# A change to a kernel

A Trainium2 kernel in raw Bass. Each change is traced through the code before it is run; then its result is given, and at the end why.

## The inputs

From the reference program:

~~~python
D_MODEL = 1024
BATCH = 1
SEQ = 128
DEPTH = 1
DEC_BATCH = 1
DEC_SEQ = 512
PAST_LEN = 128
GRID_W = 64
RMS_EPS = 1e-6
DN_HEADS = 8
DN_DK = 128
DN_DV = 128
DN_WK = DN_HEADS * DN_DK
DN_WV = DN_HEADS * DN_DV
DN_CONV = 3
DN_CHUNK = 64
NA_HEADS = 8
NA_HD = 64
NA_W = NA_HEADS * NA_HD
NA_KR = 8
NA_KC = 16
NA_QCB = 16
NA_SLAB = 32
NA_NCB = GRID_W // NA_QCB
FFN_HIDDEN = -(-8 * D_MODEL // (3 * 256)) * 256
OFF_Z = 2 * DN_WK + DN_WV
OFF_BETA = OFF_Z + DN_WV
OFF_A = OFF_BETA + 2 * DN_HEADS
OFF_NA = OFF_A + 2 * DN_HEADS
OFF_GATE = OFF_NA + 3 * NA_W
N_IN = OFF_GATE + 2 * D_MODEL
kernel_name = 'hybrid_deltanet_natten_dit_step'
_drawn_inputs = setup_inputs
def setup_inputs(seed: int = 0) -> dict:
    key = jax.random.key(seed)
    ks = jax.random.split(key, 26)
    f32 = jnp.float32
    D = D_MODEL
    def nrm(k, shape, s):
        return jax.random.normal(k, shape, f32) * s
    dt = jnp.exp(jax.random.uniform(ks[13], (DEPTH, 2, DN_HEADS), f32, math.log(1e-3), math.log(1e-1)))
    return {
        'x_prompt': nrm(ks[0], (BATCH, SEQ, D), 1.0),
        'x_sample': nrm(ks[1], (DEC_BATCH, DEC_SEQ, D), 1.0),
        'c': nrm(ks[2], (DEC_BATCH, D), 1.0),
        'cache_na_k': nrm(ks[3], (DEC_BATCH, DEPTH, PAST_LEN, NA_HEADS, NA_HD), 1.0),
        'cache_na_v': nrm(ks[4], (DEC_BATCH, DEPTH, PAST_LEN, NA_HEADS, NA_HD), 1.0),
        'state_dn': nrm(ks[5], (DEC_BATCH, DEPTH, 2, DN_HEADS, DN_DK, DN_DV), DN_DK ** -0.5),
        'c_ctx': nrm(ks[6], (D,), 1.0),
        'w_ada': nrm(ks[7], (DEPTH, D, 6 * D), 0.5 * D ** -0.5),
        'b_ada': nrm(ks[8], (DEPTH, 6 * D), 0.02),
        'norm1_g': 1.0 + nrm(ks[9], (DEPTH, D), 0.02),
        'w_in': nrm(ks[10], (DEPTH, D, N_IN), D ** -0.5),
        'dn_conv': nrm(ks[11], (DEPTH, DN_CONV, 2 * DN_WK + DN_WV), DN_CONV ** -0.5),
        'dn_a_log': jnp.log(jax.random.uniform(ks[12], (DEPTH, 2, DN_HEADS), f32, 1.0, 16.0)),
        'dn_dt_bias': dt + jnp.log(-jnp.expm1(-dt)),
        'dn_norm_g': 1.0 + nrm(ks[14], (DEPTH, DN_DV), 0.02),
        'w_pa': nrm(ks[15], (DEPTH, DN_WV, D), DN_WV ** -0.5),
        'na_qnorm_g': 1.0 + nrm(ks[16], (DEPTH, NA_HD), 0.02),
        'na_knorm_g': 1.0 + nrm(ks[17], (DEPTH, NA_HD), 0.02),
        'na_rpb': nrm(ks[18], (DEPTH, NA_HEADS, 2 * NA_KR - 1, 2 * NA_KC - 1), 0.1),
        'w_pb': nrm(ks[19], (DEPTH, NA_W, D), NA_W ** -0.5),
        'w_out': nrm(ks[20], (DEPTH, D, D), D ** -0.5),
        'norm2_g': 1.0 + nrm(ks[21], (DEPTH, D), 0.02),
        'ffn_w1': nrm(ks[22], (DEPTH, D, FFN_HIDDEN), D ** -0.5),
        'ffn_w3': nrm(ks[23], (DEPTH, D, FFN_HIDDEN), D ** -0.5),
        'ffn_w2': nrm(ks[24], (DEPTH, FFN_HIDDEN, D), FFN_HIDDEN ** -0.5),
    }
def setup_inputs(seed=0):
    import zlib
    import numpy as np
    out = dict(_drawn_inputs(seed))
    spreads = {}
    factors = {'cache_na_k': 5.32,
     'cache_na_v': 3.913,
     'state_dn': 6.653,
     'dn_norm_g': 26.873,
     'na_qnorm_g': 8.0,
     'na_knorm_g': 8.21,
     'na_rpb': 64.0,
     'norm2_g': 8.0}
    for name, (base, spread) in spreads.items():
        noise = np.random.default_rng([zlib.crc32(name.encode()), seed]).standard_normal(out[name].shape)
        drawn = base * np.exp(spread * noise) if base else spread * noise
        out[name] = jnp.asarray(drawn.astype(out[name].dtype))
    for name, factor in factors.items():
        out[name] = (out[name] * factor).astype(out[name].dtype)
    return out
~~~

## The kernel

This version passes the check below. Parts that the changes do not touch are left out, as marked.

~~~python
from contextlib import ExitStack
import numpy as np
import concourse.bass as bass
from concourse import mybir
F32 = mybir.dt.float32
F32R = mybir.dt.float32r
ACT = mybir.ActivationFunctionType
ALU = mybir.AluOpType
AX = mybir.AxisListType
ds = bass.ds
P = 128
D = 1024
KD = D // P
# ... lines 14 to 16 left out
CT = LAT // P
# ... lines 18 to 38 left out
LE, GE, GT, LT, ID, ONE, EIGHT = range(7)
# ... lines 40 to 164 left out
def next_pair(at, j):
    p, i = j // NT, j % NT
    names = at.get(i, ())
# ... lines 168 to 268 left out
def build(nc, A):
    top = ExitStack()
    with top:
# ... lines 272 to 281 left out
        cols = sb("cols", [P, 160])
        mods = sb("mods", [P, 48, 2])
        gain1 = sb("gain1", [P, KD, 2])
        gain2 = sb("gain2", [P, KD, 2])
        epsc = sb("epsc", [P, 2])
        csT = sb("csT", [P, KD, 32])
# ... lines 288 to 292 left out
        ps = top.enter_context(nc.psum_tensor("ps", [P, 8, 512], F32))
        mid = top.enter_context(ExitStack())
        hT, h_big = sb_rounded("hT", [P, KD, TOK], mid)
        WE, WE_r = (t[:, 2:4, :].rearrange("p a c -> p (a c)")[:, 0:D].rearrange("p (k c) -> p k c", k=KD) for t in (naT, naT_r))
        stage = naT[:, 0, :]
        def wide_block(t):
            return t.rearrange("p a c -> p (a c)")[:, 0:KD * 4 * P].rearrange("p (k c) -> p k c", k=KD)
        IDN = sq_c[:, ID, :]
        SEL = lv_c[:, 2 * len(LEVELS), 0:2]
        ONES = sq_c[:, ONE, :]
# ... lines 303 to 309 stand in the diff
        ld_vec = sem("ld_vec")
        ld_x = [sem(f"ld_x{t}") for t in range(NT)]
        ld_wp = [[sem(f"ld_wp{i}{j}") for j in range(2)] for i in range(4)]
        ld_wa = [sem(f"ld_wa{j}") for j in range(2)]
# ... lines 314 to 325 left out
        h_done = sem("h_done")
# ... lines 327 to 330 left out
        ada_mm = sem("ada_mm")
        ada_row = sem("ada_row")
        ada_sel = sem("ada_sel")
        ada_out = sem("ada_out")
        gain_done = sem("gain_done")
# ... lines 336 to 339 left out
        ba_act = sem("ba_act")
# ... lines 341 to 433 left out
        WH = [WAH_r[:, (2 + i) * D:(3 + i) * D].rearrange("p (k c) -> p k c", k=KD) for i in range(2)]
# ... lines 435 to 438 left out
        xin = sb("xin", [P, NT, D], start)
# ... lines 440 to 445 left out
        alog = sb("alog", [P, 2 * H], start)
        dtb = sb("dtb", [P, 2 * H], start)
        wa_last = sb("wa_last", [P, KD, 4 * P], start)
        WP = [wide_block(oT[:, :, :]), WAf.rearrange("p (k c) -> p k c", k=KD), wide_block(whole), wa_last]
        xinf = xin[:, :, :].rearrange("p t c -> p (t c)")
        xn = xinf.rearrange("p (k c) -> p k c", k=KD)
        squares = sqx[:, :, :].rearrange("p j c -> p (j c)")[:, 0:D]
        arow0 = squares.rearrange("p (j c) -> p j c", j=2)
        diag = rstd[:, :].rearrange("p (t c) -> p t c", t=NT)
        OPENING_BIG = {"q": naT_r[:, :, :].rearrange("p a c -> p (a c)")[:, 0:D].rearrange("p (k c) -> p k c", k=KD),
                       "k": oT_r[:, :, :].rearrange("p a c -> p (a c)")[:, 4 * D:5 * D].rearrange("p (k c) -> p k c", k=KD),
# ... lines 457 to 494 left out
        S = sb("S", [P, 2, P], dn)
# ... lines 496 to 500 left out
        raws = sb("raws", [P, 3, TOK + 4], dn)
# ... lines 502 to 553 left out
        def both_kinds(bank):
            return ps[:, bank, 0:2 * P].rearrange("p (j c) -> p j c", j=2)
# ... lines 556 to 574 left out
        HT = TOK // 2
# ... lines 576 to 600 left out
        RAW = 2 * D
# ... lines 602 to 659 left out
        def _(e):
# ... lines 661 to 666 left out
            e.dma_start(rows[48:56, 0, :], A["norm1_g"][0].rearrange("(r c) -> r c", c=P)).then_inc(ld_vec, 16)
            e.dma_start(rows[56:64, 0, :], A["norm2_g"][0].rearrange("(r c) -> r c", c=P)).then_inc(ld_vec, 16)
            e.dma_start(rows[64:65, 0, :], A["dn_norm_g"]).then_inc(ld_vec, 16)
            e.dma_start(rows[65:73, 0, :], A["c"][0].rearrange("(r c) -> r c", c=P)).then_inc(ld_vec, 16)
# ... lines 671 to 686 stand in the diff
            e.dma_start(alog[:, :], A["dn_a_log"].rearrange("o d h -> o (d h)").partition_broadcast(P)).then_inc(ld_ba, 16)
            e.dma_start(dtb[:, :], A["dn_dt_bias"].rearrange("o d h -> o (d h)").partition_broadcast(P)).then_inc(ld_ba, 16)
# ... lines 689 to 695 stand in the diff
            e.wait_ge(x_out, 2 * NT)
            e.dma_start(x_dram[:, :, :], xs[:, :, :]).then_inc(st_x, 16)
            def decay_rows(h):
                e.dma_start(GCB[:, :, :], gc_dram.rearrange("(d h) c -> h d c", d=2)[ds(h, 1), :, :].rearrange("o d c -> (o d) c").partition_broadcast(P)).then_inc(ld_gc, 16)
            def strip_in(kind, h):
                e.wait_ge(strip[kind], h)
                e.dma_start(W[:, slot[kind], :, :], w_in[:, :, ds("qkv".index(kind) * D + h * P, P)]).then_inc(ld_w[kind], 16)
# ... lines 703 to 708 left out
            def opening(h, decays_of_next):
# ... lines 710 to 719 left out
                e.dma_start(WA, w_ada[:, :, ds((16 + h * 4) * P, 2 * P)]).then_inc(ld_wa[0], 16)
            def ada_second(h):
                e.wait_ge(pe_dn.sem, pe_dn.value(h, "ada half"))
                e.dma_start(WA, w_ada[:, :, ds((18 + h * 4) * P, 2 * P)]).then_inc(ld_wa[1], 16)
# ... lines 724 to 752 left out
            e.wait_ge(ada_sel, 4)
# ... lines 754 to 761 left out
            e.dma_start(rpb_dram[0:1, 32:32 + NA_H * RPB], A["na_rpb"][0].rearrange("h a b -> (h a b)").unsqueeze(0)).then_inc(rpb_pad, 16)
# ... lines 763 to 944 left out
        def _(e):
# ... lines 946 to 949 left out
            for t in range(NT):
                e.wait_ge(ld_x[t], 16)
                for j in range(2):
# ... lines 953 to 955 left out
                    for k in range(4):
                        m = e.transpose(ps[:, 1 + n % 4, k * P:(k + 1) * P], xin[:, t, (4 * j + k) * P:(4 * j + k + 1) * P], IDN)
                    m.then_inc(x_turned, 1)
            for t in range(NT):
                e.wait_ge(diag_done, t + 1)
                dst = ps[:, 5, t * P:(t + 1) * P] if t < CT else ps[:, 6, 0:P]
                m = e.matmul(dst, ONES, diag[:, t, :], start=True, stop=True, skip_group_check=True)
# ... lines 963 to 966 left out
            def ada_rows(bank, n, w, arrived, count):
                for k in range(KD):
                    if k < len(arrived) * 4 and k % 4 == 0:
                        e.wait_ge(arrived[k // 4], count)
                    j = k % 4
# ... lines 972 to 985 stand in the diff
                    for b, (a, n) in enumerate(HALVES):
                        m = e.matmul(ps[:, bank + b, 0:n], w[:, k, :], x[:, k, a:a + n], start=k == 0 and i == 0, stop=k == KD - 1 and i == 2, skip_group_check=True)
                return m
            def opening_mm(kind, k):
                if k == 0:
                    e.wait_ge(pro_lo, {"q": 1, "k": 3, "v": 4}[kind])
                m = dense(OPENING_BIG[kind], W_r[:, slot[kind], :, :], k, 2 if kind == "k" else 0)
                if k == KD - 1:
                    m.then_inc(strip[kind], 1)
            def logits_mm(k):
                if k == 0:
                    e.wait_ge(pro_lo, 2)
                for b, (a, n) in enumerate(HALVES):
                    e.matmul(ps[0:8 * H, 4 + b, 0:n], wbas[:, k, :, :].rearrange("p s c -> p (s c)"), h_big[:, k, a:a + n], start=k == 0, stop=False, skip_group_check=True)
                for b, (a, n) in enumerate(HALVES):
                    m = e.matmul(ps[0:4 * H, 4 + b, 0:n], wbas[:, k, 0, :], h_small[:, k, a:a + n], start=False, stop=k == KD - 1, skip_group_check=True)
                if k == KD - 1:
                    m.then_inc(ba_mm, 1)
# ... lines 1004 to 1028 stand in the diff
                if k == 1:
                    e.wait_ge(ba_T, 1)
                    for t in range(NT):
                        m = e.matmul(ps[:, 6, 64 + t * 32:96 + t * 32], baT[:, t * P:(t + 1) * P], lv_c[0:8 * H, 2 * len(LEVELS), :], start=True, stop=True, skip_group_check=True)
# ... lines 1033 to 1035 left out
            for n, (mat, d) in enumerate(((LE, 0), (GE, 1), (GT, 0), (LT, 1), (ONE, 0), (ONE, 1))):
                m = e.matmul(ps[:, 4, n * 40:(n + 1) * 40], sq_c[:, mat, :], gl[:, :, d * H:(d + 1) * H], start=True, stop=True, skip_group_check=True)
            m.then_inc(cum_mm, 1)
            for d, t in ((0, CT), (1, CT), *((d, t) for d in range(2) for t in range(CT))):
                dst = ps[:, (5, 7)[d], t * P:(t + 1) * P] if t < CT else ps[:, 6, (2 + d) * P:(3 + d) * P]
                m = e.matmul(dst, gl[:, t, d * H:d * H + 1].to_broadcast([P, P]), sq_c[:, LE + d, :], start=True, stop=True, skip_group_check=True)
# ... lines 1042 to 1044 left out
            for d in range(2):
                for t in range(NT):
                    dst = ps[32 * d:32 * d + H, t // CT, (t % CT) * P:(t % CT + 1) * P]
                    m = e.matmul(dst, sp[:, 3, t, d * H:(d + 1) * H], sq_c[:, LE + d, :], start=True, stop=True, skip_group_check=True)
            m.then_inc(gc_mm, 1)
            def norm_mm(i):
                w, t = i // NT, i % NT
                return e.matmul(ps[:, 6, i:i + 1], sqkq[:, t, w, :], sq_c[:, ONE, 0:1], start=True, stop=True, skip_group_check=True)
# ... lines 1053 to 1066 left out
            def head(h, part, odd=0):
# ... lines 1068 to 1109 left out
                for t in range(NT):
                    m = e.matmul(ps[:, 5 + t // 2, (t % 2) * 256:(t % 2) * 256 + 256], kq[:, t, 0, :], kq[:, t, :, :], start=True, stop=True, skip_group_check=True)
# ... lines 1112 to 1116 left out
                for w in range(2):
                    for t in range(NT):
# ... lines 1119 to 1121 left out
                        m = e.transpose(dst, src, IDN)
# ... lines 1123 to 1126 left out
                e.matmul(ps[:, 5, :], sq_c[:, EIGHT, :], V[:, 0:8, :].rearrange("p u c -> p (u c)"), start=True, stop=True, skip_group_check=True)
                m = e.matmul(ps[:, 6, 0:P], sq_c[:, EIGHT, :], V[:, 8:10, :].rearrange("p u c -> p (u c)"), start=True, stop=True, skip_group_check=True)
                pe_dn.done(m, "R")
                def wide(name, one, other):
                    for u in range(U):
                        g, r = 32 * (u % 4), u // 4 * P
                        m = e.matmul(ps[g:g + 32, 5, r:r + P], one[:, u, :], other[:, u, :], start=True, stop=True, skip_group_check=True)
                    pe_dn.done(m, f"{name} wide")
                def turn_wide(name):
                    for r in range(3):
                        m = e.transpose(ps[:, 6, r * P:(r + 1) * P], across[:, r, :], IDN)
                    pe_dn.done(m, name)
                for n in (3, 4, 5):
                    filler(fill, before[f"P{n}"])
                    wait(dve_dn, f"X{n - 1}")
# ... lines 1142 to 1156 left out
                pe_dn.done(ada_rows(4, 2 * P, WA, ld_wa[0:1], h * 16 + 16), "ada half")
                filler(fill, before["P6"])
                wait_apart(e, vec_out, (act_dn.sem, act_dn.value(h, "Y5")), (dve_dn.sem, dve_dn.value(h, "Y5")))
                for u in (t + d * NT for t in range(NT) for d in range(2)):
                    lo, hi, d = (0, 64, 0) if u < NT else (64, 0, 1)
                    c = (u % NT) * 64
                    m = e.matmul(ps[hi:hi + 64, 5 + d, c:c + 64], LNT[lo:lo + 64, u, hi:hi + 64], X64[lo:lo + 64, u % NT, :], start=True, stop=True, skip_group_check=True)
# ... lines 1164 to 1167 left out
                for u in (t + d * NT for t in range(NT) for d in range(2)):
                    lo, hi, d = (0, 64, 0) if u < NT else (64, 0, 1)
                    c = (u % NT) * 64
                    m = e.matmul(ps[lo:lo + 64, 2 + d, c:c + 64], P6c[hi:hi + 64, u % NT, :], XT[hi:hi + 64, u, hi:hi + 64], start=True, stop=True, skip_group_check=True)
# ... lines 1172 to 1177 left out
                for s in range(NT):
                    tile = ((CT, CT), (0, 3), (1, 2), (2, 1), (3, 0))[s]
                    if s:
                        for d in range(2):
                            if s > 1:
                                wait(dve_dn, f"S {s - 1} {'fb'[d]}")
                            for w in range(2):
                                m = e.matmul(ps[:, 2 + d, w * P:(w + 1) * P], kq[:, tile[d], w, :], S[:, d, :], start=True, stop=True, skip_group_check=True)
# ... lines 1186 to 1237 left out
                wait(dve_dn, "o normed")
# ... lines 1239 to 1381 left out
            for n in range(KD):
# ... lines 1383 to 1385 left out
                for k in range(KP):
                    if n == 0:
                        e.wait_ge(na_lo, k + 1)
                    for i, (w, x) in enumerate(((pb_big[:, n % 2, k, :], na_big[k]), (pb_big[:, n % 2, k, :], naT_r[:, k, :]), (pb_small[n % 4][:, k, :], na_big[k]))):
                        for b, (a, c) in enumerate(HALVES):
                            m = e.matmul(ps[:, 2 * (n % 2) + b, 0:c], w, x[:, a:a + c], start=k == 0 and i == 0, stop=k == KP - 1 and i == 2, skip_group_check=True)
# ... lines 1392 to 1402 left out
            def sums_of_squares(k):
                for b, (a, n) in enumerate(SEG):
                    m = e.matmul(ps[:, 6 + b, 0:n], ONES, sq2[:, k, a:a + n], start=k == 0, stop=k == 1, skip_group_check=True)
                return m
            def first_up():
# ... lines 1408 to 1412 left out
                for k in range(KD):
                    e.wait_ge(xg_lo_done, k + 1)
                    for s in range(2):
                        for n, (wp, xp) in enumerate(((0, 0), (0, 1), (1, 0))):
                            for b, (a, c) in enumerate(HALVES):
                                m = e.matmul(ps[:, UP_BANKS[0][s] + b, 0:c + 2 * b], w_first[wp][:, s, k, :], xg_part[xp][:, k, a:a + c + 2 * b],
                                             start=k == 0 and n == 0, stop=k == KD - 1 and n == 2, skip_group_check=True)
# ... lines 1420 to 1423 left out
            def plain_up(p):
                if p == 2:
                    wait(dve_ff, "t up")
                for k in range(KD):
# ... lines 1428 to 1432 left out
                    for s in range(2):
                        i = slot_of((("A11", "A21"), ("A12", "A22"))[k // 4][s])
                        for n, (w, xp) in enumerate(((w_big, 0), (w_big, 1), (w_small_r, 0))):
                            for b in range(2):
                                m = e.matmul(ps[:, UP_BANKS[p][s] + b, 0:HT], w[i][:, k % 4, :], operand(xp, k, b), start=k == 0 and n == 0, stop=k == KD - 1 and n == 2, skip_group_check=True)
# ... lines 1438 to 1440 left out
            def product(p, o, bank, start):
# ... lines 1442 to 1445 left out
                for k in range(KD // 2):
                    for n, (w, x) in enumerate(((w_big, x_part[0]), (w_big, x_part[1]), (w_small_r, x_part[0]))):
                        m = e.matmul(ps[:, bank, 0:HT], w[i][:, k, :], x[i][:, k, :], start=start and k == 0 and n == 0, stop=k == KD // 2 - 1 and n == 2, skip_group_check=True)
# ... lines 1449 to 1469 left out
            def down(q, g, s):
# ... lines 1471 to 1475 left out
                for k in range(KH):
                    if g == 0 and s == 0 and k in (0, KH - 1):
                        wait(dve_ff, f"lo {q * KH + (KH - 1 if k else KH - 2)}")
                    for n, (w, xp) in enumerate(((w_big_down[s][:, k, :], 0), (w_big_down[s][:, k, :], 1), (w_small_r[3 * s + k // 4][:, k % 4, :], 0))):
                        for b, (a, c) in enumerate(HALVES):
                            m = e.matmul(ps[:, DOWN_BANKS[s] + b, 0:c], w, a_part[xp][:, tile_of(k), a:a + c], start=k == 0 and n == 0, stop=k == KH - 1 and n == 2, skip_group_check=True)
                pe_ff.done(m, f"down {q} {g} {s}")
            def turn_y(g, s):
# ... lines 1484 to 1486 left out
                for t in range(NT):
                    m = e.transpose(ps[:, TURN_BANKS[s] + t // CT, (t % CT) * P:(t % CT + 1) * P], xo[:, s, t * P:(t + 1) * P], IDN)
# ... lines 1489 to 1503 left out
        def _(e):
# ... lines 1505 to 1515 left out
            e.activation(csT[:, :, 0:2], ps[:, 0, 65:81].rearrange("p (a k) -> p k a", a=2), ACT.Silu).then_inc(cond_silu, 1)
            e.activation(cols[:, 0:65], ps[:, 0, 0:65], ACT.Copy)
            e.activation(cols[:, CONV:CONV + 72], ps[:, 0, 128:200], ACT.Copy).then_inc(vec_out, 1)
            e.preload_act_table_set("natural_log_exp_and_others")
            e.wait_ge(ss_done, 1)
            for b, (a, n) in enumerate(SEG):
                m = e.activation(rstd[:, a:a + n], ps[:, 5 + b, 0:n], ACT.Ln, bias=epsc[:, 0:1], scale=1.0 / D)
            m.then_inc(rstd_done, 1)
            e.wait_ge(rstd_done, 1)
            e.activation(rstd[:, :], rstd[:, :], ACT.Exp, scale=-0.5).then_inc(rstd_done, 1)
            def ada_out_row(n):
# ... lines 1527 to 1533 stand in the diff
                e.activation(raws[:, j, 1:1 + HT], ps[:, bank, 0:HT], ACT.Copy)
                e.activation(raws[:, j, 1 + HT:1 + LAT], ps[:, bank + 1, 0:LAT - HT], ACT.Copy)
                e.activation(raws[:, j, 2 + LAT:2 + TOK], ps[:, bank + 1, LAT - HT:HT], ACT.Copy).then_inc(raw[kind], 1)
            def opening_big(dst, w, arrived, value):
                e.wait_ge(arrived, value)
                e.activation(dst, w, ACT.Copy).then_inc(pro_hi, 1)
            def round_h(k):
# ... lines 1541 to 1560 stand in the diff
            for b, (a, n) in enumerate(HALVES):
                m = e.activation(baT[:, a:a + n], ps[0:8 * H, 4 + b, 0:n], ACT.Copy)
            m.then_inc(ba_T, 1)
            raw_out("k", 1, 2)
            e.wait_ge(ba_dve, 1)
            e.activation(sp[:, 1, :, :], sp[:, 0, :, :], ACT.Abs).then_inc(ba_act, 1)
            e.wait_ge(ba_act, 2)
            e.activation(sp[:, 2, :, :], sp[:, 1, :, :], ACT.Exp, scale=-1.0).then_inc(ba_act, 1)
            e.wait_ge(ba_act, 3)
            e.activation(sp[:, 1, :, :], sp[:, 2, :, :], ACT.Ln, bias=1.0).then_inc(ba_act, 1)
# ... lines 1571 to 1587 left out
            def decay(turn):
                e.wait_ge(pool_dn.sem, pool_dn.value(turn, "dt"))
                act_dn.done(e.activation(dt[:, :, :], dt[:, :, :], ACT.Exp), "decay")
# ... lines 1591 to 1597 left out
            for n in range(6):
                kind, d = (EG, EG, EK, EK, GL, GL)[n], n % 2
                src = ps[:, 4, n * 40:(n + 1) * 40].rearrange("p (t h) -> p t h", h=H)
                m = e.activation(pu[:, :, kind, d, :].rearrange("p h t -> p t h"), src, ACT.Exp)
            m.then_inc(prm_done, 1)
            bet = ba[:, :, 0:2 * H].rearrange("p t (d h) -> p t d h", d=2)
            for d in range(2):
                m = e.activation(pu[:, :, BETA, d, :].rearrange("p h t -> p t h"), bet[:, :, d, :], ACT.Exp, scale=-1.0)
# ... lines 1606 to 1612 left out
            e.activation(dt[:, :, :], dt[:, :, :], ACT.Exp).then_inc(ba_act, 1)
# ... lines 1614 to 1630 left out
            e.wait_ge(ba_act, 5)
# ... lines 1632 to 1636 left out
            def head(h, part, odd=0):
# ... lines 1638 to 1704 left out
                wait(pe_dn, "ada half")
                wait(pe_dn, "ada", h - 1)
                act_dn.done(e.activation(arow_a[:, :], ps[:, 4, 0:2 * P], ACT.Copy), "ada half")
# ... lines 1708 to 1929 left out
            for n in range(KD):
# ... lines 1931 to 1934 left out
                if n == 0:
                    e.activation(xg_big[:, :, TOK:XG], mods[:, 24:32, :], ACT.Copy)
# ... lines 1937 to 1951 left out
            for b, (a, n) in enumerate(SEG):
                m = e.activation(rstd2[:, a:a + n], ps[:, 6 + b, 0:n], ACT.Ln, bias=epsc[:, 0:1], scale=1.0 / D)
            m.then_inc(rstd2_done, 1)
            e.wait_ge(rstd2_done, 1)
            e.activation(rstd2[:, :], rstd2[:, :], ACT.Exp, scale=-0.5).then_inc(rstd2_done, 1)
            for k in range(KD):
                e.wait_ge(xn2_done, k + 1)
                for c, (a, n) in enumerate(SEG):
                    m = e.activation(exact[:, k, a:a + n], h2[:, k % 2, a:a + n], ACT.Identity, scale=gain2[:, k, c:c + 1], bias=mods[:, 24 + k, c:c + 1])
# ... lines 1961 to 1968 left out
            def keep(name, p):
                step, bank, to = {"snap1": ("P1", 6 + p % 2, sg[:, 0:HT]), "s5": ("P5", 3, c22[:, :]), "snap2": ("P6", 6 + p % 2, sg[:, HT:TOK])}[name]
                wait(pe_ff, f"{step} {p}")
                wait(dve_ff, f"hid {p - 1}" if name == "snap1" or p == FIRST else f"hid1 {p - 1}")
                act_ff.done(e.activation(to, ps[:, bank, 0:HT], ACT.Copy), f"{name} {p}")
            def silu(half, p):
                wait(dve_ff, f"{('C11', 'C12')[half]} {p}")
                row = sg[:, half * HT:(half + 1) * HT]
                act_ff.done(e.activation(row, row, ACT.Silu), f"silu{half} {p}")
# ... lines 1978 to 2060 left out
        def _(e):
            dve_dn.pass_to("taps")
            dve_dn.settle(e)
            e.memset(csT[:, :, :], 0.0)
# ... lines 2065 to 2069 left out
            def opening_kind(kind, n):
                opening_small(W_r[:, slot[kind], :, :], W[:, slot[kind], :, :], OPENING_BIG[kind], n)
            e.wait_ge(ld_const, 16)
            for t in range(NT):
                e.wait_ge(ld_x[t], 16)
                e.tensor_tensor_reduce(squares, xin[:, t, :], xin[:, t, :], 1.0, 0.0, ALU.mult, ALU.add, cols[:, SSQ + t:SSQ + t + 1]).then_inc(sq_done, 1)
                e.wait_ge(sq_done, t + 1)
# ... lines 2077 to 2099 stand in the diff
                    m = e.tensor_scalar(xn[:, k, a:a + n], xn[:, k, a:a + n], gain1[:, k, b:b + 1], mods[:, k, b:b + 1], ALU.mult, ALU.add)
                m.then_inc(h_exact, 1)
# ... lines 2102 to 2132 stand in the diff
            def conv_piece(name, turn):
                kind, w = name[0], TOK + 1
                j = "qkv".index(kind)
                out, centre = conv[:, j, 1:1 + w], raws[:, j, 1:1 + w]
# ... lines 2137 to 2140 left out
                elif name == kind + "1":
                    e.wait_ge(dve_dn.sem, dve_dn.value(turn, f"conv {kind}0"))
                    m = e.scalar_tensor_tensor(out, raws[:, j, 0:w], taps[:, 0, j:j + 1], out, ALU.mult, ALU.add)
                else:
                    e.wait_ge(dve_dn.sem, dve_dn.value(turn, f"conv {kind}1"))
                    m = e.scalar_tensor_tensor(out, raws[:, j, 2:2 + w], taps[:, 2, j:j + 1], out, ALU.mult, ALU.add)
# ... lines 2147 to 2149 left out
            def row_scales(turn):
# ... lines 2151 to 2155 left out
                rk = rn[:, 0, :].unsqueeze(1).to_broadcast([P, 2, NT])
# ... lines 2157 to 2166 left out
            e.tensor_scalar(cols[:, GQ:GQ + 1], cols[:, GQ:GQ + 1], float(NA_D) ** -0.5, None, ALU.mult).then_inc(gain_q, 1)
            e.wait_ge(ba_turned, 1)
            logits = ps[:, 6, 64:64 + NT * 32].rearrange("p (t c) -> p t c", t=NT)
            e.tensor_tensor(sp[:, 0, :, :], logits[:, :, 2 * H:4 * H], dtb[:, :].unsqueeze(1).to_broadcast([P, NT, 2 * H]), ALU.add).then_inc(ba_dve, 1)
# ... lines 2171 to 2174 left out
            e.wait_ge(ba_act, 4)
            e.tensor_tensor(sp[:, 2, :, :], sp[:, 3, :, :], sp[:, 1, :, :], ALU.add).then_inc(ba_dve, 1)
# ... lines 2177 to 2179 left out
            e.tensor_tensor(sp[:, 3, :, :], sp[:, 0, :, :], alog[:, :].unsqueeze(1).to_broadcast([P, NT, 2 * H]), ALU.mult).then_inc(ba_dve, 1)
# ... lines 2181 to 2191 left out
            for u in range(U):
# ... lines 2193 to 2196 left out
                m = e.scalar_tensor_tensor(dt[:, u, :], src, params[:, 0, NG, u:u + 1], msk[:, d, :], ALU.add, ALU.add)
# ... lines 2198 to 2203 left out
            e.tensor_scalar(params[:, :, BETA, :], params[:, :, BETA, :], 1.0, None, ALU.add).then_inc(prm_done, 1)
# ... lines 2205 to 2216 left out
            def head(h, part, odd=0):
# ... lines 2218 to 2243 left out
                own8 = OWN8.unsqueeze(1).unsqueeze(3).to_broadcast([P, U, 4, 8])
                done(e.tensor_tensor(Lown[:, :, :].rearrange("p u (b c) -> p u b c", b=4), L32[:, :, :].rearrange("p u (b c) -> p u b c", b=4), own8, ALU.mult), "L own")
                wait(dve_dn, "L own")
                done(e.tensor_reduce(L8.rearrange("p (u c) -> p u c", u=U), Lown[:, :, :].rearrange("p u (b c) -> p u c b", b=4), AX.X, ALU.add), "L8")
                wait(dve_dn, "L8")
                cells = [P, 8 * U, 8]
                done(e.tensor_tensor(V[:, :, :].rearrange("p u (i j) -> p (u i) j", i=8), L8.unsqueeze(2).to_broadcast(cells), ROW8.unsqueeze(1).to_broadcast(cells), ALU.mult), "V")
                small("1")
                done(e.tensor_copy(X8.rearrange("p (u c) -> p u c", u=U), ROW8.unsqueeze(1).to_broadcast([P, U, 8])), "X one")
                wait(pe_dn, "turn k v")
                vb = nrm[:, 0, 0:CT].unsqueeze(2).to_broadcast([P, CT, P])
# ... lines 2255 to 2258 left out
                for t in range(7):
                    n = 7 - t
                    wait(dve_dn, f"lane {t - 1}" if t else "X one")
# ... lines 2262 to 2267 left out
                    done(e.tensor_tensor(others, others, term, ALU.add), f"lane {t}")
                wait(dve_dn, "lane 6")
                done(e.tensor_tensor(Xc[:, :, :].rearrange("p u (b c) -> p u b c", b=4), X8.rearrange("p (u c) -> p u c", u=U).unsqueeze(2).to_broadcast([P, U, 4, 8]), own8, ALU.mult), "X2")
                def turn_x(n):
                    wait(dve_dn, f"X{n}")
# ... lines 2273 to 2278 left out
                for n in (3, 4):
                    wait(pe_dn, f"P{n}")
                    mask = lv_c[:, 2 * (n - 3):2 * (n - 3) + 2, :].unsqueeze(2).to_broadcast([P, 2, NT, 32])
# ... lines 2282 to 2284 left out
                    done(e.tensor_tensor(Xc[:, :, :], Xc[:, :, :], ps[:, 6, 0:U * 32].rearrange("p (u c) -> p u c", u=U), ALU.add), f"X{n}")
# ... lines 2286 to 2422 left out
            def minimum(g):
# ... lines 2424 to 2430 left out
                add = bm[:, hh, c if c < CT else 0, lo:hi]
# ... lines 2432 to 2486 left out
            e.tensor_tensor(mods[:, 16:48, :], mods[:, 16:48, :], cols[:, B_ADA + 16:B_ADA + 48].unsqueeze(2).to_broadcast([P, 32, 2]), ALU.add).then_inc(mods_done, 1)
            e.wait_ge(mods_done, 1)
            e.scalar_tensor_tensor(gain2[:, :, :], mods[:, 32:40, :], 1.0, cols[:, N2:N2 + 8].unsqueeze(2).to_broadcast([P, KD, 2]), ALU.add, ALU.mult).then_inc(mods_done, 1)
            e.tensor_scalar(mods[:, 16:24, :], mods[:, 16:24, :], 0.5, None, ALU.mult).then_inc(mods_done, 1)
            e.wait_ge(mods_done, 3)
            for n in range(KD):
# ... lines 2493 to 2502 left out
                e.tensor_tensor(ysum[:, i, :], yB[:, i, :], hT[:, n, :], ALU.add).then_inc(y_sum, 1)
# ... lines 2504 to 2532 left out
            for n in range(KD):
# ... lines 2534 to 2537 left out
                if 1 <= n < KD - 1:
                    e.wait_ge(sq2_done, n + 1)
                    e.tensor_tensor(sq2[:, 0, :], sq2[:, 0, :], sq2[:, 1, :], ALU.add).then_inc(sq2_sum, 1)
# ... lines 2541 to 2575 left out
            def first_hidden():
                wait(act_ff, "silu 0")
                wait(dve_ff, "t up")
                for c, (a, n) in enumerate(SEG):
                    m = e.scalar_tensor_tensor(hid[:, a:a + n], hid[:, a:a + n], bias2[:, 1, c:c + 1], sg[:, a:a + n], ALU.add, ALU.mult)
# ... lines 2581 to 2595 left out
            def sum_up(name, p):
                step, kept, bank, to = {"C11": ("P2", "snap1", 2, sg[:, 0:HT]), "C22": ("P7", "s5", 6 + p % 2, c22[:, :]), "C12": ("P3", "snap2", 3, sg[:, HT:TOK])}[name]
                wait(pe_ff, f"{step} {p}")
                wait(act_ff, f"{kept} {p}")
                dve_ff.done(e.tensor_tensor(to, to, ps[:, bank, 0:HT], ALU.add), f"{name} {p}")
            def hidden(half, p):
                if half:
# ... lines 2603 to 2611 left out
            def result(q, g, s):
# ... lines 2613 to 2615 left out
                for b, a, n, c in PIECES:
                    x = xT[:, 2 * g + s, a:a + n]
                    m = e.scalar_tensor_tensor(xo[:, s, a:a + n] if q else x, ps[:, DOWN_BANKS[s] + b, a - b * HT:a - b * HT + n], mods[:, 2 * g + s + 40, c:c + 1], x, ALU.mult, ALU.add)
# ... lines 2619 to 2695 left out
        def _(e):
            e.memset(zrow[:, :], 0.0).then_inc(zrow_done, 1)
            e.sem_inc(strip["z"], 1)
            e.sem_inc(st_S, 32)
# ... lines 2700 to 2705 stand in the diff
            e.wait_ge(prm_done, 4)
            e.wait_ge(zero_done, 2)
            pool_dn.pass_to("dt")
            pool_dn.leave_out("dt")
            pool_dn.settle(e)
            def decays(h):
                e.wait_ge(ld_gc, h * 16)
                own = params[:, ds(h, 1), NG, :].rearrange("p o (d t) -> p (o d) t", d=2).unsqueeze(3).to_broadcast([P, 2, NT, P])
                e.tensor_tensor(typed(dt[:, :, :]), GCB[:, :, :].rearrange("p d (t c) -> p d t c", t=NT), own, ALU.add).then_inc(dt_sub, 1)
                e.wait_ge(dt_sub, h)
                upto = msk[:, :, :].unsqueeze(2).to_broadcast([P, 2, NT, P])
                pool_dn.done(e.tensor_tensor(typed(dt[:, :, :]), typed(dt[:, :, :]), upto, ALU.add), "dt")
            def head(h, more):
# ... lines 2719 to 2724 left out
                pool_dn.done(e.tensor_tensor(typed(AT[:, :, :]), kqs[:, :, 1, :].unsqueeze(1).to_broadcast([P, 2, NT, P]), typed(dtm[:, :, :]), ALU.mult), "A")
# ... lines 2726 to 2739 left out
            def bias_of(p, c, hh):
# ... lines 2741 to 2748 left out
                for j in range(len(tiles)):
                    dst = bm[:, hh, c, at + j * P:at + (j + 1) * P].rearrange("p (r x) -> p r x", r=ROWS)
                    m = e.tensor_tensor(dst, b[:, rel + j, :, :], w[:, rel + j, :].unsqueeze(1).to_broadcast([P, ROWS, KC]), ALU.add)
# ... lines 2752 to 2758 left out
            def sums_of_weights(p):
# ... lines 2760 to 2767 left out
                pool_ff.done(e.tensor_tensor(s1, a21, a22, ALU.add), f"S1 {p}")
# ... lines 2769 to 2778 left out
_INS = ["x_prompt", "x_sample", "c", "cache_na_k", "cache_na_v", "state_dn", "c_ctx", "w_ada", "b_ada", "norm1_g", "w_in",
        "dn_conv", "dn_a_log", "dn_dt_bias", "dn_norm_g", "w_pa", "na_qnorm_g", "na_knorm_g", "na_rpb", "w_pb", "w_out",
        "norm2_g", "ffn_w1", "ffn_w3", "ffn_w2"]
_OUTS = [("y_prompt", (1, CTX, D)), ("y_sample", (1, LAT, D)), ("new_k", (1, 1, CTX, NA_H, NA_D)),
# ... lines 2783 to 2795 left out
~~~

## The check

Each version is built for the chip and then run in the instruction-level simulator with its race detector on. The run must end, and the outputs must be finite and agree with the reference within bounds. A version can fail by a data race, a semaphore race, a deadlock, NaN or inf, wrong values, a read of memory that it has not written, or a refusal by the build. The simulator fills memory that was never written with NaN and refuses most reads of bytes that still belong to an earlier tile. The race detector takes semaphore waits and drains, with what follows from them, as order. Queue order serves between TensorE's matmuls and transposes, except in the row-tile case below; on another engine it does not order a compute instruction's write after an earlier compute instruction's read, whatever the distance. It also counts as data races, when nothing orders them, two engines on one PSUM bank and 32-partition quadrant, reads included; two matmuls from different row tiles of one tiling mode into one bank and quadrant; and two Pool instructions in which different Q7 cores both read or both write the same 16 partitions, the cores being counted from each operand's start partition. A wait on an engine's compute instruction covers its earlier compute instructions. Most reads of SBUF or PSUM bytes last written under another tensor's name are refused, padding included.

## Change 1, to the kernel above

~~~diff
--- before.py
+++ after.py
@@ -303,7 +303,8 @@
         OWN8 = lv_c[:, 2 * len(LEVELS) + 1, 0:4]
         ROW8 = lv_c[:, 2 * len(LEVELS) + 1, 4:12]
         B_ADA, N1, N2, DNG, CONV, SSQ = 0, 48, 56, 64, 65, 144
-        ADA_ORDER, ADA_BANK = (0, 2, 1, 3), (6, 7, 7, 6)
+        WP_OF, ROW_BANK, TURNED = (0, 2, 1, 3), (1, 6, 6, 6), 7
+        QW = 2 * P
         w_in = A["w_in"][0].rearrange("(k p) n -> p k n", p=P)
         w_ada = A["w_ada"][0].rearrange("(k p) n -> p k n", p=P)
         ld_const = sem("ld_const")
@@ -671,16 +672,16 @@
             e.dma_start(rows[73:81, 0, :], A["c_ctx"].rearrange("(r c) -> r c", c=P)).then_inc(ld_vec, 16)
             e.dma_start(rows[0:72, 1, :], A["dn_conv"][0].rearrange("t (r c) -> (t r) c", c=P)).then_inc(ld_vec, 16)
             e.dma_start(lv_c[:, :, :], A["levels"].rearrange("p (a b) -> p a b", b=32)).then_inc(ld_vec, 16)
-            def ada_in(i):
-                for j in range(2):
-                    e.dma_start(WP[i][:, 4 * j:4 * j + 4, :], w_ada[:, 4 * j:4 * j + 4, i * 4 * P:(i + 1) * 4 * P]).then_inc(ld_wp[i][j], 16)
+            def ada_in(n):
+                i = WP_OF[n]
+                for s in range(2):
+                    e.dma_start(WP[i][:, :, s * QW:(s + 1) * QW], w_ada[:, :, s * D + n * QW:s * D + (n + 1) * QW]).then_inc(ld_wp[i][s], 16)
             def opening_in(kind):
                 off = "qkv".index(kind) * D
                 e.dma_start(W[:, slot[kind], :, :], w_in[:, :, off:off + P]).then_inc(ld_w[kind], 16)
             ada_in(0)
-            ada_in(2)
             opening_in("q")
-            opening_in("k")
+            ada_in(1)
             e.dma_start(sq_c[:, 0:ID, :], squares_in[:, 0:ID, :]).then_inc(ld_ba, 16)
             e.dma_start(sq_c[:, EIGHT, :], squares_in[:, EIGHT, :]).then_inc(ld_ba, 16)
             e.dma_start(wba[:, :, :], w_in[:, :, OFF_BETA:OFF_BETA + 4 * H]).then_inc(ld_ba, 16)
@@ -689,7 +690,8 @@
             for j, name in enumerate(("na_qnorm_g", "na_knorm_g")):
                 for hh in range(2):
                     e.dma_start(cols[NA_D * hh:NA_D * (hh + 1), GQ + j:GQ + j + 1], A[name].rearrange("o d -> d o")).then_inc(ld_ba, 16)
-            ada_in(1)
+            opening_in("k")
+            ada_in(2)
             ada_in(3)
             opening_in("v")
             e.dma_start(WE, w_in[:, :, OFF_NA:OFF_NA + P]).then_inc(ld_e, 16)
@@ -972,14 +974,22 @@
                     m = e.matmul(ps[32 * j:32 * j + 32, bank, 0:n], csT[:, k, :], w[:, k, :], start=k < 4, stop=k >= 4, skip_group_check=True)
                 return m
             def ada_group(n):
-                i = ADA_ORDER[n]
-                if n == 3:
-                    e.wait_ge(ada_row, 3)
-                ada_rows((1, 2, 6, 6)[n], 4 * P, WP[i], ld_wp[i], 16).then_inc(ada_mm, 1)
+                i, bank = WP_OF[n], ROW_BANK[n]
+                if n >= 2:
+                    e.wait_ge(ada_row, n)
+                for s in range(2):
+                    e.wait_ge(ld_wp[i][s], 16)
+                    for k in range(KD):
+                        j = k % 4
+                        m = e.matmul(ps[32 * j:32 * j + 32, bank, s * QW:(s + 1) * QW], csT[:, k, :], WP[i][:, k, s * QW:(s + 1) * QW],
+                                     start=k < 4, stop=k >= 4, skip_group_check=True)
+                m.then_inc(ada_mm, 1)
             def ada_select(n):
                 e.wait_ge(ada_row, n + 1)
+                if n:
+                    e.wait_ge(ada_out, 2 * n - 1)
                 for c in range(4):
-                    m = e.transpose(ps[:, ADA_BANK[n], c * P:(c + 1) * P], arow0[:, n % 2, c * P:(c + 1) * P], IDN)
+                    m = e.transpose(ps[:, TURNED, c * P:(c + 1) * P], arow0[:, n % 2, c * P:(c + 1) * P], IDN)
                 m.then_inc(ada_sel, 1)
             def dense(big, small, k, bank=0):
                 for i, (w, x) in enumerate(((big, h_big), (big, h_small), (small, h_big))):
@@ -1004,25 +1014,21 @@
             e.wait_ge(cond_silu, 1)
             e.wait_ge(x_out, 2 * NT)
             ada_group(0)
-            ada_group(1)
             ada_select(0)
-            ada_select(1)
             e.wait_ge(vec_out, 1)
             e.wait_ge(rstd_done, 1)
-            for k in range(KD):
-                if k == 2:
-                    ada_group(2)
-                if k == 3:
-                    ada_group(3)
-                e.wait_ge(h_done, k + 1)
-                opening_mm("q", k)
-                if k == 3:
-                    ada_select(2)
-                    ada_select(3)
-                for held in {0: (), 1: (0, 1), 2: (), 3: (2, 3)}.get(k, (k,)):
-                    logits_mm(held)
-                for held in {0: (), 1: (0, 1), 2: (), 3: (2, 3), 6: (), 7: (6, 7)}.get(k, (k,)):
-                    opening_mm("k", held)
+            for n in range(4):
+                for k in (2 * n, 2 * n + 1):
+                    e.wait_ge(h_done, k + 1)
+                    opening_mm("q", k)
+                if n < 3:
+                    ada_group(n + 1)
+                logits_mm(2 * n)
+                if n < 3:
+                    ada_select(n + 1)
+                logits_mm(2 * n + 1)
+                for k in (2 * n, 2 * n + 1):
+                    opening_mm("k", k)
             e.wait_ge(raw["q"], 1)
             for k in range(KD):
                 opening_mm("v", k)
@@ -1527,7 +1533,7 @@
                 e.wait_ge(ada_mm, n + 1)
                 if n >= 2:
                     e.wait_ge(ada_sel, n - 1)
-                e.activation(arow0[:, n % 2, :], ps[:, (1, 2, 6, 6)[n], :], ACT.Copy).then_inc(ada_row, 1)
+                e.activation(arow0[:, n % 2, :], ps[:, ROW_BANK[n], :], ACT.Copy).then_inc(ada_row, 1)
             def raw_out(kind, h1, bank=0):
                 j = "qkv".index(kind)
                 e.wait_ge(strip[kind], h1)
@@ -1541,20 +1547,22 @@
                 e.wait_ge(h_exact, k + 1)
                 e.activation(h_big[:, k, :], xn[:, k, :], ACT.Copy).then_inc(h_round, 1)
             ada_out_row(0)
-            ada_out_row(1)
             opening_big(OPENING_BIG["q"], W[:, slot["q"], :, :], ld_w["q"], 16)
             round_h(0)
+            round_h(1)
             opening_big(wbas[:, :, 0, :], wba[:, :, :], ld_ba, 16 * 9)
-            round_h(1)
+            e.activation(alog[:, :], alog[:, :], ACT.Exp).then_inc(ba_act, 1)
+            ada_out_row(1)
             opening_big(OPENING_BIG["k"], W[:, slot["k"], :, :], ld_w["k"], 16)
-            e.activation(alog[:, :], alog[:, :], ACT.Exp).then_inc(ba_act, 1)
-            for k in range(2, KD // 2):
-                round_h(k)
+            round_h(2)
+            round_h(3)
             ada_out_row(2)
+            round_h(4)
+            round_h(5)
             ada_out_row(3)
             opening_big(OPENING_BIG["v"], W[:, slot["v"], :, :], ld_w["v"], 16)
-            for k in range(KD // 2, KD):
-                round_h(k)
+            round_h(6)
+            round_h(7)
             e.wait_ge(zero_done, 3)
             raw_out("q", 1)
             e.wait_ge(ba_mm, 1)
@@ -2077,23 +2085,22 @@
                 e.tensor_scalar(diag[:, t, :], IDN, cols[:, SSQ + t:SSQ + t + 1], None, ALU.mult).then_inc(diag_done, 1)
             e.wait_ge(rstd_done, 2)
             e.wait_ge(x_out, 2 * NT)
-            for k in range(KD):
+            def normed(k):
                 e.tensor_tensor(xn[:, k, :], xs[:, k, :], rstd[:, :], ALU.mult).then_inc(xn_done, 1)
-            def gains(half):
-                a, z = 4 * half, 4 * half + 4
+            def gains(n):
+                a, z = 2 * n, 2 * n + 2
                 both_rows = mods[:, 0:16, :].rearrange("p (s k) c -> p s k c", s=2)[:, :, a:z, :]
-                b = cols[:, B_ADA:B_ADA + 16].rearrange("p (s k) -> p s k", s=2)[:, :, a:z].unsqueeze(3).to_broadcast([P, 2, 4, 2])
+                b = cols[:, B_ADA:B_ADA + 16].rearrange("p (s k) -> p s k", s=2)[:, :, a:z].unsqueeze(3).to_broadcast([P, 2, 2, 2])
+                e.wait_ge(ada_sel, n + 1)
+                parts = ps[:, TURNED, :].rearrange("p (s k g r) -> p s k r g", s=2, k=2, g=4)
                 for j in range(2):
-                    n = 2 * half + j
-                    e.wait_ge(ada_sel, n + 1)
-                    parts = ps[:, ADA_BANK[n], :].rearrange("p (k g r) -> p k r g", k=4, g=4)[:, :, 0:2, :]
-                    m = e.tensor_reduce(both_rows[:, j, :, :], parts, AX.X, ALU.add)
+                    m = e.tensor_reduce(both_rows[:, j, :, :], parts[:, j, :, 0:2, :], AX.X, ALU.add)
                 m.then_inc(ada_out, 1)
-                e.wait_ge(ada_out, 2 * half + 1)
+                e.wait_ge(ada_out, 2 * n + 1)
                 e.tensor_tensor(both_rows, both_rows, b, ALU.add).then_inc(ada_out, 1)
-                e.wait_ge(ada_out, 2 * half + 2)
-                e.scalar_tensor_tensor(gain1[:, a:z, :], mods[:, 8 + a:8 + z, :], 1.0, cols[:, N1 + a:N1 + z].unsqueeze(2).to_broadcast([P, 4, 2]), ALU.add, ALU.mult).then_inc(gain_done, 1)
-                e.wait_ge(gain_done, half + 1)
+                e.wait_ge(ada_out, 2 * n + 2)
+                e.scalar_tensor_tensor(gain1[:, a:z, :], mods[:, 8 + a:8 + z, :], 1.0, cols[:, N1 + a:N1 + z].unsqueeze(2).to_broadcast([P, 2, 2]), ALU.add, ALU.mult).then_inc(gain_done, 1)
+                e.wait_ge(gain_done, n + 1)
             def exact_h(k):
                 e.wait_ge(xn_done, k + 1)
                 for b, (a, n) in enumerate(SEG):
@@ -2102,31 +2109,42 @@
             def small_h(k):
                 e.wait_ge(h_round, k + 1)
                 e.tensor_tensor(h_small[:, k, :], xn[:, k, :], h_big[:, k, :], ALU.subtract).then_inc(h_done, 1)
+            for k in range(4):
+                normed(k)
             e.wait_ge(vec_out, 1)
             gains(0)
             exact_h(0)
+            exact_h(1)
             opening_kind("q", 1)
             small_h(0)
-            exact_h(1)
+            small_h(1)
             opening_small(wbas[:, :, 1, :], wba[:, :, :], wbas[:, :, 0, :], 2)
-            small_h(1)
-            opening_kind("k", 3)
+            normed(4)
+            normed(5)
+            gains(1)
             exact_h(2)
             exact_h(3)
+            opening_kind("k", 3)
             small_h(2)
             small_h(3)
+            normed(6)
+            normed(7)
             e.wait_ge(ld_ba, 16 * 9)
             e.tensor_scalar(msk[:, :, :], sq_c[:, LE:GE + 1, :], 1.0, -NEG, ALU.subtract, ALU.mult).then_inc(zero_done, 1)
-            opening_kind("v", 4)
-            gains(1)
+            gains(2)
+            exact_h(4)
+            exact_h(5)
+            small_h(4)
+            small_h(5)
+            gains(3)
+            exact_h(6)
+            small_h(6)
+            exact_h(7)
+            small_h(7)
             e.memset(raws[:, :, 0:1], 0.0)
             e.memset(raws[:, :, 1 + LAT:2 + LAT], 0.0)
             e.memset(raws[:, :, 2 + TOK:4 + TOK], 0.0).then_inc(zero_done, 1)
-            exact_h(4)
-            for k in range(KD // 2, KD):
-                if k < KD - 1:
-                    exact_h(k + 1)
-                small_h(k)
+            opening_kind("v", 4)
             def taps_of(h):
                 ctap = cols[:, CONV:CONV + 72].rearrange("p (t j h) -> p t j h", t=3, j=3)
                 dve_dn.done(e.tensor_copy(taps[:, :, :], ctap[:, :, :, ds(h, 1)].rearrange("p t j o -> p t (j o)")), "taps")
@@ -2700,6 +2718,7 @@
             e.memset(XT[:, :, :], 0.0)
             e.memset(X64[:, :, :], 0.0)
             e.wait_ge(ada_mm, 2)
+            e.wait_ge(h_done, KD)
             e.memset(LNTd[:, :, :], 0.0)
             e.memset(LNTp[:, :, :], 0.0)
             e.memset(XTd[:, :, :], 0.0).then_inc(zrow_done, 1)
~~~

### Trace

1. Hunks in order.
   - Names: `ADA_ORDER`/`ADA_BANK` become `WP_OF`, `ROW_BANK=(1,6,6,6)`, `TURNED=7`, `QW=256`.
   - DMA: `ada_in(n)` loads 256 shift and 256 scale columns into `WP[WP_OF[n]]`, counted on `ld_wp[i][s]`. The load order changes.
   - PE: `ada_group` and `ada_select` are rewritten, and the q/logits/k loop becomes four rounds.
   - ACT: the row bank changes, and the order of `ada_out_row`, `opening_big` and `round_h` changes.
   - DVE: `normed`, `gains(n)` in quarters, new order; `opening_kind("v", 4)` comes last.
   - Pool: an added `e.wait_ge(h_done, KD)`.

2. Column mapping. For n=0, s=0 takes columns 0:256 and s=1 takes 1024:1280, which are chunks 0,1 and 8,9 of the 128-wide rows of `mods`. For n=3 they are 768:1024 and 1792:2048, chunks 6,7 and 14,15. The transposes put c=0..3 in bank 7 as (s,k), each 128 wide as (g,r) with r=512/16=32. `parts[:, j, :, 0:2, :]` is [P,2,2,4], reduced over g into `both_rows[:, j]`, [P,2,2]. The bias slice [P,2,2,1] broadcasts to [P,2,2,2], and `gain1` takes `mods[:, 8+a:8+z]`. Shapes and values agree.

3. Accumulation flags. In one bank, s=0 runs k=0..7 and s=1 follows. Does the s=1 `start=k < 4` damage s=0? The Trainium skill's PSUM page says `first_mm` clears bits over the bank and quadrant but leaves data. The s=0 sums are complete by then, and s=1 writes columns 256:512. For s=1, k=4..7 add to the k=0..3 result of the same quadrant j. The sums are right.

4. Loads. Each `ld_wp[i][s]` gets exactly one increment of 16 and one wait of 16, so no two transfers share a count. Each of the nine `ld_ba` transfers (two `sq_c`, `wba`, `alog`, `dtb`, four `cols`) is still issued, matching `16 * 9`.

5. Bank 1. Group 0 writes it after `x_out` 2*NT. ACT reads it in `ada_out_row(0)`. q then writes banks 0 and 1; before that PE passed `ada_row` 1 in `ada_select(0)`. Bank 0's ACT reads are covered by `vec_out`.

6. Bank 6. ACT reads it in the `Ln` over `5 + b`; PE waits `rstd_done` 1 before group 1, and the same wait frees bank 5 for logits. Group 2 waits `ada_row` 2, group 3 waits `ada_row` 3: each is the completed read of the previous row. The later `ps[:, 6, 64...]` write waits `ba_T`, which ACT raises after `ada_out_row(3)`.

7. Bank 7. Select 1 waits `ada_out` 1, select 2 waits 3, select 3 waits 5. `gains(n)` raises 2n+1 with its second reduce, which covers the first. Thus each select follows the DVE reads of the preceding one. A later use, `(5,7)[d]`, follows PE's `h_done` 8, and that follows `gains(3)`. Printed earlier users are transposes in banks 1..4, sums in 5 and 6, and vectors in 0, so bank 7 is free for select 0.

8. `arow0`. Row n%2 is rewritten for n=2 after `ada_sel` 1 and for n=3 after `ada_sel` 2, the selects that read those halves. Its bytes are `squares`; ACT reaches row 0 only past its own `rstd_done` and `ss_done`, which trace back through `diag_done` to `sq_done`.

9. First round for a deadlock. PE does group 0, select 0, then needs `h_done` 1 and `pro_lo` 1. DVE does `gains(0)` on `ada_sel` 1, exact 0 and 1, then q's small part on `pro_hi` 1; ACT issued that right after row 0. ACT rounds 0 and 1, DVE raises `h_done` 2. PE runs q 0,1 and group 1; logits 0 needs `pro_lo` 2, which comes from ACT's `wbas` and needs no further PE work. ACT's row 1 meets `ada_mm` 2, select 1 meets `ada_row` 2 and `ada_out` 1, and `gains(1)` meets `ada_sel` 2.

10. Middle round. ACT rounds the k weights before `round_h(2)`. DVE does exact 2,3, then k's small part as `pro_lo` 3, which PE's k 0,1 await. `h_done` 4 releases q 2,3; group 2 needs `ada_row` 2; ACT's row 2 needs `ada_mm` 3 and stands after `round_h(3)`. Select 2 then gives `ada_sel` 3 for `gains(2)`.

11. Last rounds. Exact 4,5 lead to `round_h(4)` and `(5)`, `h_done` 6, group 3, row 3, select 3, `gains(3)`. ACT does the v weights (`pro_hi` 4) before `round_h(6)`; that waits only on a load. DVE's exact 6, small 6, exact 7, small 7 match ACT's order. Afterwards the `raws` memsets give `zero_done` and v's small part gives `pro_lo` 4. ACT's q copy needs `zero_done` 3 and not v; PE's v needs `raw["q"]` and `pro_lo` 4. No cycle appears.

12. Same-engine order on DVE. `normed(k)` raises `xn_done` in order 0..7, and `exact_h(k)` waits k+1. `exact_h` also follows `gain_done` n+1, behind the bias add on `ada_out` 2n+2. `small_h` waits `h_round`, which implies `h_exact`. Late `normed(4..7)` writes the old `xin` bytes; the PE reads of them closed with `x_out` and the DVE reads with `sq_done`. `rstd` has no printed writer in between.

13. Moved protection from aliasing. ACT's q weights and `wbas`, and DVE's first `h_small`, formerly followed `ada_mm` 2 and now follow only `ada_mm` 1. Could any overlap `WP[2]`, that is `whole`? q's rounded copy is in `naT_r`. `h_small` must survive until the v products, while Pool cleared parts of the `LNTd` group after only `ada_mm` 2, so an overlap there is implausible. The location of `wbas` is in left-out lines. k's copy is at `oT` 4D:5D, beyond `WP[0]`'s 0:4D. The v copy still follows `ada_mm` 4, and the `raws` clear still follows `ada_sel` 4. `msk` still follows `ada_sel` 2.

14. Pool. Its `ada_mm` 2 wait still means that group 1 has read `WP[2]`. The new wait needs `h_done` 8. Steps 9 to 11 reach that count without a Pool increment in the printed lines. `prm_done` and decay work come later. Hidden waits on `zrow_done` cannot be checked.

15. `ba_act`: the `alog` exponential still raises 1, before `Abs`, and stands behind the `ld_ba` wait. `gain_done` and `ada_out` now total 4 and 8; other users, if any, are unseen. Removed names have no other printed use.

16. Weighing: no fault is found. The riskiest new access is the single bank 7 reused by four selects against DVE reduces, closed by `e.wait_ge(ada_out, 2 * n - 1)`. The remaining doubt is the hidden placement of `wbas`. The forecast is that the version passes.

Verdict before the run: it passes the check (chance of passing: 83 in 100).

### Result

The version passed the check. It also gave the right result on a Trainium2 chip.

## Why change 1 passed

A near version failed with a data race:

~~~text
RaceCondition: Single-core race (core 0)
WRITE(raws) without proper synchronization with prior op WRITE(wa_last) that updates ld_wp30 to 16, but this WRITE only waited on ld_wp30 >= 0. The prior op is SDMA packets on HWDGE queue of SP (qSPDynamicHW) engines 0,1,2,3,4,5,6,7,8,9,10,11,12,13,14,15 (#31 on engine 0).
Prior Instruction I-83 :  SP DMACopy out=[dt.float32@wa_last_set:[[4096, 128], [512, 8], [1, 256]]] in=[dt.float32@in_w_ada_set+768:[[6144, 128], [786432, 8], [1, 256]]] queue=qSPDynamicHW mode=Copy oob_is_err=True cce_op=AluOpType.bypass single_packet=False ant_dge_precooked=True  update:S[ld_wp30]+=16
[cut]
~~~

From that version to this one:

~~~diff
--- before.py
+++ after.py
@@ -2132,7 +2132,4 @@
             e.wait_ge(ld_ba, 16 * 9)
             e.tensor_scalar(msk[:, :, :], sq_c[:, LE:GE + 1, :], 1.0, -NEG, ALU.subtract, ALU.mult).then_inc(zero_done, 1)
-            e.memset(raws[:, :, 0:1], 0.0)
-            e.memset(raws[:, :, 1 + LAT:2 + LAT], 0.0)
-            e.memset(raws[:, :, 2 + TOK:4 + TOK], 0.0).then_inc(zero_done, 1)
             gains(2)
             exact_h(4)
@@ -2145,4 +2142,7 @@
             exact_h(7)
             small_h(7)
+            e.memset(raws[:, :, 0:1], 0.0)
+            e.memset(raws[:, :, 1 + LAT:2 + LAT], 0.0)
+            e.memset(raws[:, :, 2 + TOK:4 + TOK], 0.0).then_inc(zero_done, 1)
             opening_kind("v", 4)
             def taps_of(h):
~~~

The message shows that `raws` reuses bytes of `wa_last`. They are allocated under different scopes, `dn` and `start`. `WP[3]` is `wa_last`, and `ld_wp30` counts its first half: `WP_OF[3]` is 3 and the source offset 768 is 3 * `QW`.

In the passing version the three `raws` memsets stand after `small_h(7)`, hence after `gains(3)`. That call runs `e.wait_ge(ada_sel, n + 1)` with value 4. Select 3 waited for `ada_row` 4, ACT's row 3 for `ada_mm` 4, and group 3 for `e.wait_ge(ld_wp[i][s], 16)` on both halves. The chain therefore covers the DMA's landing and the matmuls' reads of `wa_last`.

In the near version the memsets stood before `gains(2)`. The highest count DVE had met by then was `ada_sel` 2, whose chain reaches groups 0 and 1, that is `WP[0]` and `WP[2]`. Nothing ordered the clear after `ld_wp30`, so the detector reports `>= 0`. The old kernel was covered too: its memsets followed `gains(1)`, which then waited for `ada_sel` 4.

The deciding rule is in the Trainium skill's DMA page: data has landed only once the full increment has arrived. The overlap itself comes from the message.

The trace in hindsight. Step 13 holds the deciding fact, "the `raws` clear still follows `ada_sel` 4", but it does not connect this with the bytes of `wa_last` or with `ld_wp[3]`. Step 16 names bank 7 as the riskiest access; its closure in step 7 is sound, yet the near version broke on the memset's place. Step 13 guessed about overlaps of `h_small` and rested on left-out lines for `wbas`; step 14 left hidden `zrow_done` waits open, and step 15 unseen users of `gain_done` and `ada_out`. The pass settles these for the checker, and the chip run gave the right result.

To carry over. When quarters or halves of a staged load are reordered, check each write into a buffer of a later scope that may reuse the staging bytes. The semaphore chain before it must reach the last load's full count and the last read of that staging buffer.
